# Start-up loads of the first stage: the order of the sync-queue transfers and the slots of the first up-projection weights

A Trainium2 kernel in Tile, reviewed for correctness before it was run.

## The reference

~~~python
import jax
import jax.numpy as jnp
from jax import lax
import numpy as np
D_MODEL = 1024
BATCH = 1
SEQ = 256
DEPTH = 2
GRID_W = 64
CTX_LEN = 256
N_MIXERS = 3
CHUNK = 64
EPS = 1e-6
ALPHA = (2 * DEPTH) ** 0.25
BETA = (8 * DEPTH) ** -0.25
M_INNER = 2 * D_MODEL
M_HEADS = 4
M_DV = M_INNER // M_HEADS
M_DQK = M_DV // 2
M_CONV = 3
A_HEADS = 8
A_QLORA = 384
A_KVLORA = 256
A_DNOPE = 128
A_DROPE = 64
A_DV = 128
ROPE_BASE = 10000.0
Q_BLOCK = 128
G_HEADS = 4
G_DK = D_MODEL // (2 * G_HEADS)
G_DV = D_MODEL // G_HEADS
G_RANK = 16
G_TAU = 16.0
FFN_DIM = 2816
FFN_CONV = 3
kernel_name = "hybrid_mlstm_mla_gla_convffn_trunk"
def _count(kind):
    return len(range(kind, DEPTH, N_MIXERS))
def _layer_norm(x, g, b):
    xf = x.astype(jnp.float32)
    mu = jnp.mean(xf, -1, keepdims=True)
    var = jnp.mean(jnp.square(xf - mu), -1, keepdims=True)
    return ((xf - mu) * lax.rsqrt(var + EPS)).astype(x.dtype) * g + b
def _rms_norm(x, g):
    xf = x.astype(jnp.float32)
    return (xf * lax.rsqrt(jnp.mean(jnp.square(xf), -1, keepdims=True) + EPS)).astype(x.dtype) * g
def _head_rms_norm(x, g):
    B, T, H, d = x.shape
    return _rms_norm(x, g.reshape(H, d)).reshape(B, T, H * d)
def _dwconv(x, w, b):
    k = w.shape[0]
    y = lax.conv_general_dilated(x, w[:, None, :].astype(x.dtype), (1,), [(k // 2, k // 2)],
                                 dimension_numbers=("NWC", "WIO", "NWC"),
                                 feature_group_count=x.shape[-1])
    return y + b
def _modulation(cond, w, b):
    m = jax.nn.silu(cond) @ w + b
    return jnp.split(m[:, None, :], 6, axis=-1)
def _modulate(x, shift, scale):
    return x * (1 + scale) + shift
def _axial_angles(n_tokens):
    rows = n_tokens // GRID_W
    row = jnp.repeat(jnp.arange(rows, dtype=jnp.float32), GRID_W)
    col = jnp.tile(jnp.arange(GRID_W, dtype=jnp.float32), rows)
    n_freq = A_DROPE // 4
    inv_freq = ROPE_BASE ** (-jnp.arange(n_freq, dtype=jnp.float32) / n_freq)
    return row[:, None] * inv_freq, col[:, None] * inv_freq
def _rope_half(x, ang):
    x1, x2 = jnp.split(x, 2, axis=-1)
    cos = jnp.cos(ang).astype(x.dtype)
    sin = jnp.sin(ang).astype(x.dtype)
    return jnp.concatenate([x1 * cos - x2 * sin, x2 * cos + x1 * sin], -1)
def _axial_rope(x, ang_row, ang_col):
    xr, xc = jnp.split(x, 2, axis=-1)
    return jnp.concatenate([_rope_half(xr, ang_row), _rope_half(xc, ang_col)], -1)
def _time_flip(a, direction):
    return jnp.flip(a, axis=2) if direction == 1 else a
def _two_way(scan_fn, shared_c, gates_c, shared_l, gates_l, init):
    out_c, out_l = None, None
    for d in range(2):
        args_c = [_time_flip(a, d) for a in shared_c + tuple(g[d] for g in gates_c)]
        hc, state = scan_fn(*args_c, init)
        args_l = [_time_flip(a, d) for a in shared_l + tuple(g[d] for g in gates_l)]
        hl, _ = scan_fn(*args_l, state)
        hc, hl = _time_flip(hc, d), _time_flip(hl, d)
        out_c = hc if out_c is None else out_c + hc
        out_l = hl if out_l is None else out_l + hl
    return out_c, out_l
def _mlstm_chunk_scan(q, k, v, li, lf, state):
    B, H, T, _ = q.shape
    nc = T // CHUNK
    def chunks(a):
        a = a.astype(jnp.float32)
        return jnp.moveaxis(a.reshape(B, H, nc, CHUNK, *a.shape[3:]), 2, 0)
    tril = jnp.tril(jnp.ones((CHUNK, CHUNK), bool))
    def step(carry, inp):
        C, n, m = carry
        qc, kc, vc, ic, fc = inp
        b = jnp.cumsum(fc, axis=-1)
        dmat = jnp.where(tril, b[..., :, None] - b[..., None, :] + ic[..., None, :], -jnp.inf)
        inter = b + m[..., None]
        mj = jnp.maximum(inter, jnp.max(dmat, -1))
        wmat = jnp.exp(dmat - mj[..., None]) * jnp.einsum("bhjd,bhsd->bhjs", qc, kc)
        g = jnp.exp(inter - mj)
        num = g[..., None] * jnp.einsum("bhjd,bhde->bhje", qc, C) + jnp.einsum("bhjs,bhse->bhje", wmat, vc)
        den = g * jnp.einsum("bhjd,bhd->bhj", qc, n) + jnp.sum(wmat, -1)
        h = num / jnp.maximum(jnp.abs(den), jnp.exp(-mj))[..., None]
        bl = b[..., -1]
        ds = bl[..., None] - b + ic
        m_new = jnp.maximum(bl + m, jnp.max(ds, -1))
        kw = kc * jnp.exp(ds - m_new[..., None])[..., None]
        decay = jnp.exp(bl + m - m_new)
        C = decay[..., None, None] * C + jnp.einsum("bhsd,bhse->bhde", kw, vc)
        n = decay[..., None] * n + jnp.sum(kw, axis=2)
        return (C, n, m_new), h
    state, hs = lax.scan(step, state, tuple(chunks(a) for a in (q, k, v, li, lf)))
    return jnp.moveaxis(hs, 0, 2).reshape(B, H, T, -1), state
def _mlstm_inputs(h, w_up, conv_w, conv_b, w_qk, w_v, w_gates, b_gates):
    B, T, _ = h.shape
    x_m = h @ w_up
    x_c = jax.nn.silu(_dwconv(x_m, conv_w, conv_b))
    q, k = jnp.split(x_c @ w_qk, 2, axis=-1)
    q = q.reshape(B, T, M_HEADS, M_DQK).transpose(0, 2, 1, 3)
    k = k.reshape(B, T, M_HEADS, M_DQK).transpose(0, 2, 1, 3) * (M_DQK ** -0.5)
    v = (x_m @ w_v).reshape(B, T, M_HEADS, M_DV).transpose(0, 2, 1, 3)
    gates = jnp.einsum("bti,zig->zbgt", x_c, w_gates) + b_gates[:, None, :, None]
    li = gates[:, :, :M_HEADS].astype(jnp.float32)
    lf = jax.nn.log_sigmoid(gates[:, :, M_HEADS:].astype(jnp.float32))
    return (q, k, v), (li, lf)
def _mlstm_mixer(hl, hc, need_ctx, w_up, conv_w, conv_b, w_qk, w_v, w_gates, b_gates, w_og, norm_g, w_out):
    sh_l, gt_l = _mlstm_inputs(hl, w_up, conv_w, conv_b, w_qk, w_v, w_gates, b_gates)
    sh_c, gt_c = _mlstm_inputs(hc, w_up, conv_w, conv_b, w_qk, w_v, w_gates, b_gates)
    B = hl.shape[0]
    init = (jnp.zeros((B, M_HEADS, M_DQK, M_DV), jnp.float32),
            jnp.zeros((B, M_HEADS, M_DQK), jnp.float32),
            jnp.zeros((B, M_HEADS), jnp.float32))
    s_c, s_l = _two_way(_mlstm_chunk_scan, sh_c, gt_c, sh_l, gt_l, init)
    def out(h_in, s):
        Bq, T, _ = h_in.shape
        o = jax.nn.sigmoid(h_in @ w_og).reshape(Bq, T, M_HEADS, M_DV)
        hsum = o * s.transpose(0, 2, 1, 3).astype(h_in.dtype)
        return _head_rms_norm(hsum, norm_g) @ w_out
    return out(hl, s_l), (out(hc, s_c) if need_ctx else None)
def _mla_q(h, w_dq, q_norm, w_uq, ang):
    B, T, _ = h.shape
    q = (_rms_norm(h @ w_dq, q_norm) @ w_uq).reshape(B, T, A_HEADS, A_DNOPE + A_DROPE)
    if ang is None:
        return q
    q_nope, q_rope = jnp.split(q, [A_DNOPE], axis=-1)
    return jnp.concatenate([q_nope, _axial_rope(q_rope, ang[0][:, None], ang[1][:, None])], -1)
def _mla_kv(h, w_dkv, kv_norm, w_ukv, ang):
    B, T, _ = h.shape
    ckv, k_rope = jnp.split(h @ w_dkv, [A_KVLORA], axis=-1)
    if ang is not None:
        k_rope = _axial_rope(k_rope, ang[0], ang[1])
    kv = (_rms_norm(ckv, kv_norm) @ w_ukv).reshape(B, T, A_HEADS, A_DNOPE + A_DV)
    k_nope, v = jnp.split(kv, [A_DNOPE], axis=-1)
    k = jnp.concatenate([k_nope, jnp.broadcast_to(k_rope[:, :, None], (B, T, A_HEADS, A_DROPE))], -1)
    return k, v
def _attend(q, k, v):
    s = jnp.einsum("bqhd,bkhd->bhqk", q, k).astype(jnp.float32) * ((A_DNOPE + A_DROPE) ** -0.5)
    p = jax.nn.softmax(s, axis=-1).astype(v.dtype)
    return jnp.einsum("bhqk,bkhd->bqhd", p, v)
def _blocked_attend(q, k, v):
    B, T, H, d = q.shape
    qb = q.reshape(B, T // Q_BLOCK, Q_BLOCK, H, d).transpose(1, 0, 2, 3, 4)
    o = lax.map(lambda qi: _attend(qi, k, v), qb)
    return o.transpose(1, 0, 2, 3, 4).reshape(B, T, H, -1)
def _mla_mixer(hl, hc, need_ctx, ang, w_dq, q_norm, w_uq, w_dkv, kv_norm, w_ukv, w_out):
    B, T, _ = hl.shape
    kc, vc = _mla_kv(hc, w_dkv, kv_norm, w_ukv, None)
    kl, vl = _mla_kv(hl, w_dkv, kv_norm, w_ukv, ang)
    ql = _mla_q(hl, w_dq, q_norm, w_uq, ang)
    k_all = jnp.concatenate([kc, kl], axis=1)
    v_all = jnp.concatenate([vc, vl], axis=1)
    yl = _blocked_attend(ql, k_all, v_all).reshape(B, T, -1) @ w_out
    yc = None
    if need_ctx:
        qc = _mla_q(hc, w_dq, q_norm, w_uq, None)
        yc = _attend(qc, kc, vc).reshape(B, hc.shape[1], -1) @ w_out
    return yl, yc
def _gla_chunk_scan(q, k, v, la, S):
    B, H, T, _ = q.shape
    nc = T // CHUNK
    def chunks(a):
        a = a.astype(jnp.float32)
        return jnp.moveaxis(a.reshape(B, H, nc, CHUNK, *a.shape[3:]), 2, 0)
    tril = jnp.tril(jnp.ones((CHUNK, CHUNK), bool))
    def step(S, inp):
        qc, kc, vc, ac = inp
        b = jnp.cumsum(ac, axis=-2)
        inter = jnp.einsum("bhjd,bhde->bhje", qc * jnp.exp(b), S)
        rel = jnp.where(tril[:, :, None], b[:, :, :, None, :] - b[:, :, None, :, :], -jnp.inf)
        att = jnp.sum(qc[:, :, :, None, :] * kc[:, :, None, :, :] * jnp.exp(rel), axis=-1)
        o = inter + jnp.einsum("bhjs,bhse->bhje", att, vc)
        bl = b[:, :, -1:, :]
        S = jnp.exp(bl[:, :, 0, :, None]) * S + jnp.einsum("bhsd,bhse->bhde", kc * jnp.exp(bl - b), vc)
        return S, o
    S, os_ = lax.scan(step, S, tuple(chunks(a) for a in (q, k, v, la)))
    return jnp.moveaxis(os_, 0, 2).reshape(B, H, T, -1), S
def _gla_inputs(h, w_qk, w_v, w_a1, w_a2, b_a):
    B, T, _ = h.shape
    q, k = jnp.split(h @ w_qk, 2, axis=-1)
    q = q.reshape(B, T, G_HEADS, G_DK).transpose(0, 2, 1, 3) * (G_DK ** -0.5)
    k = k.reshape(B, T, G_HEADS, G_DK).transpose(0, 2, 1, 3)
    v = (h @ w_v).reshape(B, T, G_HEADS, G_DV).transpose(0, 2, 1, 3)
    z = jnp.einsum("zbtr,zrk->zbtk", jnp.einsum("btd,zdr->zbtr", h, w_a1), w_a2) + b_a[:, None, None, :]
    la = jax.nn.log_sigmoid(z.astype(jnp.float32)) / G_TAU
    la = la.reshape(2, B, T, G_HEADS, G_DK).transpose(0, 1, 3, 2, 4)
    return (q, k, v), (la,)
def _gla_mixer(hl, hc, need_ctx, w_qk, w_v, w_r, w_a1, w_a2, b_a, norm_g, w_out):
    sh_l, gt_l = _gla_inputs(hl, w_qk, w_v, w_a1, w_a2, b_a)
    sh_c, gt_c = _gla_inputs(hc, w_qk, w_v, w_a1, w_a2, b_a)
    init = jnp.zeros((hl.shape[0], G_HEADS, G_DK, G_DV), jnp.float32)
    s_c, s_l = _two_way(_gla_chunk_scan, sh_c, gt_c, sh_l, gt_l, init)
    def out(h_in, s):
        o = _head_rms_norm(s.transpose(0, 2, 1, 3).astype(h_in.dtype), norm_g)
        return (o * jax.nn.silu(h_in @ w_r)) @ w_out
    return out(hl, s_l), (out(hc, s_c) if need_ctx else None)
def _conv_ffn(h, w_in, conv_w, conv_b, w_out):
    gate, up = jnp.split(h @ w_in, 2, axis=-1)
    return (jax.nn.silu(_dwconv(gate, conv_w, conv_b)) * up) @ w_out
def setup_inputs(seed: int = 0) -> dict:
    key = jax.random.key(seed)
    keys = iter(jax.random.split(key, 48))
    D = D_MODEL
    nA, nB, nC = _count(0), _count(1), _count(2)
    def normal(shape):
        return jax.random.normal(next(keys), shape, jnp.float32)
    def dense(shape, fan_in, scale=1.0):
        return normal(shape) * (scale * fan_in ** -0.5)
    def gain(shape):
        return 1.0 + 0.05 * normal(shape)
    def bias(shape, s=0.02):
        return s * normal(shape)
    f_bias = jnp.asarray(np.linspace(3.0, 6.0, M_HEADS), jnp.float32)
    w_ukv = dense((nB, A_KVLORA, A_HEADS, A_DNOPE + A_DV), A_KVLORA)
    w_ukv = w_ukv.at[..., A_DNOPE:].multiply(BETA).reshape(nB, A_KVLORA, A_HEADS * (A_DNOPE + A_DV))
    return {
        "x": normal((BATCH, SEQ, D)),
        "c": normal((BATCH, D)),
        "ctx": normal((BATCH, CTX_LEN, D)),
        "c_ctx": normal((D,)),
        "ada_w": dense((DEPTH, D, 6 * D), D, 0.5),
        "ada_b": bias((DEPTH, 6 * D)),
        "ln_g": gain((DEPTH, 2, D)),
        "ln_b": bias((DEPTH, 2, D)),
        "ffn_w_in": dense((DEPTH, D, 2 * FFN_DIM), D, BETA),
        "ffn_conv_w": dense((DEPTH, FFN_CONV, FFN_DIM), FFN_CONV),
        "ffn_conv_b": bias((DEPTH, FFN_DIM)),
        "ffn_w_out": dense((DEPTH, FFN_DIM, D), FFN_DIM, BETA),
        "m_w_up": dense((nA, D, M_INNER), D),
        "m_conv_w": dense((nA, M_CONV, M_INNER), M_CONV),
        "m_conv_b": bias((nA, M_INNER)),
        "m_w_qk": dense((nA, M_INNER, 2 * M_HEADS * M_DQK), M_INNER),
        "m_w_v": dense((nA, M_INNER, M_HEADS * M_DV), M_INNER, BETA),
        "m_w_gates": dense((nA, 2, M_INNER, 2 * M_HEADS), M_INNER, 0.5),
        "m_b_gates": jnp.concatenate([0.1 * normal((nA, 2, M_HEADS)),
                                      f_bias + 0.1 * normal((nA, 2, M_HEADS))], axis=-1),
        "m_w_og": dense((nA, D, M_HEADS * M_DV), D),
        "m_norm_g": gain((nA, M_HEADS * M_DV)),
        "m_w_out": dense((nA, M_HEADS * M_DV, D), M_HEADS * M_DV, BETA),
        "a_w_dq": dense((nB, D, A_QLORA), D),
        "a_q_norm": gain((nB, A_QLORA)),
        "a_w_uq": dense((nB, A_QLORA, A_HEADS * (A_DNOPE + A_DROPE)), A_QLORA),
        "a_w_dkv": dense((nB, D, A_KVLORA + A_DROPE), D),
        "a_kv_norm": gain((nB, A_KVLORA)),
        "a_w_ukv": w_ukv,
        "a_w_out": dense((nB, A_HEADS * A_DV, D), A_HEADS * A_DV, BETA),
        "g_w_qk": dense((nC, D, 2 * G_HEADS * G_DK), D),
        "g_w_v": dense((nC, D, G_HEADS * G_DV), D, BETA),
        "g_w_r": dense((nC, D, G_HEADS * G_DV), D),
        "g_w_a1": dense((nC, 2, D, G_RANK), D),
        "g_w_a2": dense((nC, 2, G_RANK, G_HEADS * G_DK), G_RANK),
        "g_b_a": bias((nC, 2, G_HEADS * G_DK), 0.1),
        "g_norm_g": gain((nC, G_HEADS * G_DV)),
        "g_w_out": dense((nC, G_HEADS * G_DV, D), G_HEADS * G_DV, BETA),
    }
def reference(x, c, ctx, c_ctx, ada_w, ada_b, ln_g, ln_b,
              ffn_w_in, ffn_conv_w, ffn_conv_b, ffn_w_out,
              m_w_up, m_conv_w, m_conv_b, m_w_qk, m_w_v, m_w_gates, m_b_gates, m_w_og, m_norm_g, m_w_out,
              a_w_dq, a_q_norm, a_w_uq, a_w_dkv, a_kv_norm, a_w_ukv, a_w_out,
              g_w_qk, g_w_v, g_w_r, g_w_a1, g_w_a2, g_b_a, g_norm_g, g_w_out):
    ang = _axial_angles(x.shape[1])
    xc = ctx
    for i in range(DEPTH):
        need_ctx = i < DEPTH - 1
        kind, j = i % N_MIXERS, i // N_MIXERS
        ml = _modulation(c, ada_w[i], ada_b[i])
        mc = _modulation(c_ctx[None, :], ada_w[i], ada_b[i])
        hl = _modulate(x, ml[0], ml[1])
        hc = _modulate(xc, mc[0], mc[1])
        if kind == 0:
            yl, yc = _mlstm_mixer(hl, hc, need_ctx, m_w_up[j], m_conv_w[j], m_conv_b[j], m_w_qk[j], m_w_v[j],
                                  m_w_gates[j], m_b_gates[j], m_w_og[j], m_norm_g[j], m_w_out[j])
        elif kind == 1:
            yl, yc = _mla_mixer(hl, hc, need_ctx, ang, a_w_dq[j], a_q_norm[j], a_w_uq[j], a_w_dkv[j],
                                a_kv_norm[j], a_w_ukv[j], a_w_out[j])
        else:
            yl, yc = _gla_mixer(hl, hc, need_ctx, g_w_qk[j], g_w_v[j], g_w_r[j], g_w_a1[j], g_w_a2[j],
                                g_b_a[j], g_norm_g[j], g_w_out[j])
        x = _layer_norm(ALPHA * x + ml[2] * yl, ln_g[i, 0], ln_b[i, 0])
        f = _conv_ffn(_modulate(x, ml[3], ml[4]), ffn_w_in[i], ffn_conv_w[i], ffn_conv_b[i], ffn_w_out[i])
        x = _layer_norm(ALPHA * x + ml[5] * f, ln_g[i, 1], ln_b[i, 1])
        if need_ctx:
            xc = _layer_norm(ALPHA * xc + mc[2] * yc, ln_g[i, 0], ln_b[i, 0])
            fc = _conv_ffn(_modulate(xc, mc[3], mc[4]), ffn_w_in[i], ffn_conv_w[i], ffn_conv_b[i], ffn_w_out[i])
            xc = _layer_norm(ALPHA * xc + mc[5] * fc, ln_g[i, 1], ln_b[i, 1])
    return x
_drawn_inputs = setup_inputs
def setup_inputs(seed=0):
    import zlib
    import numpy as np
    out = dict(_drawn_inputs(seed))
    spreads = {}
    factors = {'ada_b': 4.315,
     'ffn_conv_b': 8.0,
     'm_conv_b': 7.301,
     'm_norm_g': 8.0,
     'a_w_dq': 8.0,
     'a_q_norm': 8.0,
     'a_w_uq': 8.0,
     'a_w_dkv': 4.931,
     'a_kv_norm': 8.0,
     'a_w_ukv': 3.536,
     'a_w_out': 4.612}
    for name, (base, spread) in spreads.items():
        noise = np.random.default_rng([zlib.crc32(name.encode()), seed]).standard_normal(out[name].shape)
        drawn = base * np.exp(spread * noise) if base else spread * noise
        out[name] = jnp.asarray(drawn.astype(out[name].dtype))
    for name, factor in factors.items():
        out[name] = (out[name] * factor).astype(out[name].dtype)
    return out
~~~

## The kernel before

This version passed the check below.

Parts that the change does not touch are left out, as marked.

~~~python
import numpy as np
from contextlib import ExitStack
import concourse.bass as bass
import concourse.tile as tile
from concourse import mybir
F32 = mybir.dt.float32
F32R = mybir.dt.float32r
I32 = mybir.dt.int32
AF = mybir.ActivationFunctionType
ALU = mybir.AluOpType
AX = mybir.AxisListType
D = 1024
SEQ = 256
CTX = 256
T = SEQ + CTX
DEPTH = 2
GRID_W = 64
EPS = 1e-6
ALPHA = float((2 * DEPTH) ** 0.25)
F = 2816
NF = F // 128
H0 = 4
H1 = 8
DN, DR, DV = 128, 64, 128
ROPE_BASE = 10000.0
NEG = -1e30
CW = 1024
NB, NRAW, NU, NS = 3, 3, 31, 15
SUMS = 5
AHEAD = 8
QA, QB, QC = 2, 4, 6
VE = {1: (3, 0), 2: (3, 0), 3: (3, 0)}
ADA_U, ADA_T, ADA_Q, ADA_M, ADA_F = 1.4, 1.3, 1.6, 0.6, 1.25
NUP = 6
TAIL = {"mout": 4, "aout": 7, "fout1": 6}
WIDE = {"mout": 5, "aout": 7, "fout1": 10}
YTURN = 2
YLAST = ([("y21", j) for j in range(YTURN)] + [("yt4", j) for j in range(6)] +
# ... lines 39 to 108 left out
def _pack(i):
# ... lines 110 to 185 left out
    cl = np.tile(np.arange(GRID_W, dtype=np.float32), rows)
# ... lines 187 to 192 left out
    rope = np.stack([np.tile(cc, (1, H1)), np.tile(ss, (1, H1))], 0).astype(np.float32)
# ... lines 194 to 206 left out
class Stream:
    def __init__(self, k, ids, order, ws):
# ... lines 209 to 212 left out
        self.limit = self.n
        self.raw, self.hl, self.tags = {}, {}, {}
        self.nsum = 0
        keys = [x[0] for x in order]
        self.bufs = [(0, [("raw", NRAW)] * NRAW)]
        self.bufs.append((keys.index(("vt2", 0, 0)), [("acc", 2)] * 2 + [("ar", 2), ("ar", 2), ("ar1", 1)] + [("u", NU)] * 3 + self.bufs[0][1]))
        self.bufs.append((keys.index(("gates", 0, 0)), self.bufs[0][1]))
        self.bufs.append((keys.index(("yt2", 0, 0)), self.bufs[-1][1] + [("acc", 2)] * 2 + [("ar1", 1), ("junk", 1)] +
                          [("ar", 2)] * 2))
        self.bufs.append((keys.index(("y21", 0, YTURN)), self.bufs[-1][1][:7]))
        self.bufs.append((keys.index(("aout", 0, 0)), self.bufs[-1][1] + [("ar", 2)] * 2))
        self.y0 = keys.index(("yt2", 0, 0))
        self.slot, self.t2 = [], {}
# ... lines 226 to 236 left out
    def _room(self):
# ... lines 238 to 242 left out
        tag, _, n = self.slot[self.nl]
        return [self.tags[j] for j in self.raw].count(tag) < n
    def _load(self):
        k, j = self.k, self.nl
# ... lines 247 to 251 left out
        else:
            t = k.pool.tile([128, CW], F32, tag="u" if tag == "t2" else tag, name="raw", bufs=bufs)
# ... lines 254 to 256 left out
        elif key[0] not in ("vt2", "yt2", "yt4"):
            k.nc.sync.dma_start(t[:, :cols], self.ws[n, :, :cols])
        self.raw[j] = t
        self.tags[j] = tag
        self.nl += 1
    def _sum(self, j):
        key = self.order[j][0]
        if key[0] in ("vt1", "yt1"):
            nc, pin = self.k.nc, self.k.tc.keep_in_program_order
            t2, b11, b22, b12 = [self.raw[i][:, :self.ids[key][1]] for i in range(j - 3, j + 1)]
            pin(nc.vector.tensor_add(b22, b22, b12))
            pin(nc.vector.tensor_add(t2, b22, b11))
            pin(nc.vector.tensor_add(b12, b12, b11))
    def _split(self):
# ... lines 271 to 276 left out
        while self.nsum < min(j + SUMS, max(self.limit, j + 1)):
# ... lines 278 to 280 left out
            self.nsum += 1
        raw = self.raw.pop(j)
        if wide:
            h, l = [k.pool.tile([128, CW], F32R, tag="u", name="wu", bufs=NU) for _ in range(2)]
        else:
            w = k.pool.tile([128, 2, CW], F32R, tag="w", name="w", bufs=NB)
            h, l = w[:, 0], w[:, 1]
            self.live.append(j)
        src = raw[:, :cols]
        if key[0] == "gates":
            v = h[:, 0:512].rearrange("p (k x n) -> p k x n", x=2, n=16)
# ... lines 292 to 294 left out
        else:
# ... lines 296 to 299 left out
            if key[0] == "yt2":
                t4 = ("yt4",) + key[1:]
                k.nc.gpsimd.dma_start(src, self.ws[self.ids[t4][0], :, :cols], accum_op=ALU.add)
                self.t2[t4] = raw
        self.hl[j] = (h, l)
        self.ns += 1
# ... lines 306 to 319 left out
    def pump(self, limit):
        self.limit = min(limit, self.n)
        while self.ns < self.limit and (self.order[self.ns][1] or len(self.live) < NB):
            self._split()
    def unhold(self, key=None):
        self.kept = [i for i in self.kept if key is not None and self.order[i][0][0] != key]
class K:
    def __init__(self, tc, es, off, a):
        self.tc, self.nc, self.off, self.a = tc, tc.nc, off, a
        self.pool = es.enter_context(tc.tile_pool(name="sb", bufs=1))
        self.psp = es.enter_context(tc.tile_pool(name="ps", bufs=8, space=bass.MemoryType.PSUM))
        self.dr = es.enter_context(tc.tile_pool(name="dr", bufs=1, space=bass.MemoryType.DRAM))
        self.bg, self.bg2, self.acc2, self.late = [], [], 0, []
    def u(self, name="u", dt=F32R):
        return self.pool.tile([128, 2, 512], dt, tag="u", name=name, bufs=NU)
    def uf(self, name="uf"):
        return self.pool.tile([128, 1024], F32, tag="u", name=name, bufs=NU)
    def s2(self, name="s2"):
        return self.pool.tile([128, 512], F32, tag="s2", name=name, bufs=NS)
    def hf(self, name="hf"):
        return self.pool.tile([128, 2, 256], F32R, tag="s2", name=name, bufs=NS)
    def ps(self, name="ps"):
        return self.psp.tile([128, 512], F32, tag="ps", name=name)
    def tiny(self, n, name):
        return self.pool.tile([128, n], F32, tag="tiny%d" % n, name=name, bufs=6 if n < 8 else 4 if n < 16 else 2)
    def mm3(self, out, w, x, start, stop):
        mm = self.nc.tensor.matmul
        mm(out, w[0], x[0], start=start, stop=False)
        mm(out, w[0], x[1], start=False, stop=False)
        mm(out, w[1], x[0], start=False, stop=stop)
    def split(self, hi, lo, src):
        self.nc.scalar.copy(hi, src)
        self.nc.vector.tensor_sub(lo, src, hi)
    def smc(self, name):
        o, n = self.off[name]
        return self.sm[:, o:o + n]
    def step(self, q):
        if q:
            try:
                next(q[0])
            except StopIteration:
                q.pop(0)
    def tick(self, n=1, n2=0):
        for _ in range(n):
            self.step(self.bg)
        self.acc2 += n2
        while self.acc2 >= 1:
            self.step(self.bg2)
            self.acc2 -= 1
    def take_late(self):
        self.bg, self.late = self.bg + self.late, []
    def drain(self):
        while self.bg:
            self.step(self.bg)
    def setup(self):
        nc, p = self.nc, self.pool
        a = self.a
        self.sm = p.tile([128, a["sm"].shape[1]], F32, name="sm")
        nc.sync.dma_start(self.sm[:, :32], a["sm"][:, :32])
        b1 = self.smc("ada_b")[:, 8:16]
        nc.vector.tensor_scalar(b1, b1, 1.0, None, op0=ALU.add)
        jp = p.tile([128, 128], I32, tag="s2", name="jp", bufs=NS)
        nc.gpsimd.iota(jp, pattern=[[1, 128]], base=0, channel_multiplier=-1)
        self.ident = p.tile([128, 128], F32, name="ident")
        nc.vector.tensor_scalar(self.ident, jp, 0.0, None, op0=ALU.is_equal)
        self.mask = p.tile([128, 2, 128], F32, name="mask")
        nc.vector.tensor_scalar(self.mask[:, 0], jp, 0.0, NEG, op0=ALU.is_gt, op1=ALU.mult)
        nc.vector.tensor_scalar(self.mask[:, 1], jp, 0.0, NEG, op0=ALU.is_lt, op1=ALU.mult)
        self.k1 = p.tile([128, 1], F32, name="k1")
        nc.vector.memset(self.k1, 1.0)
        self.zero = p.tile([128, 512], F32R, tag="s2", name="zero", bufs=NS)
        nc.vector.memset(self.zero.bitcast(F32), 0.0)
        self.keps = p.tile([128, 1], F32, name="keps")
        nc.vector.memset(self.keps, EPS)
        self.cond = p.tile([128, 8, 2], F32, name="cond")
        nc.scalar.activation(self.cond.rearrange("p a b -> p (a b)"), self.smc("cond"), AF.Silu)
        self.condr = p.tile([128, 8, 4], F32R, name="condr")
        self.split(self.condr[:, :, 0:2], self.condr[:, :, 2:4], self.cond)
        self.mod0 = p.tile([128, 2, 8, 2], F32, name="mod0")
        self.modc = {(0, c): self.mod0[:, c] for c in range(2)}
        self.gd = {}
        self.adav = p.tile([128, 32], F32, name="adav")
        nc.vector.memset(self.adav, 0.0)
        for l in range(2):
            for c in (3, 4) if l == 0 else (0, 1, 3, 4):
                self.modc[l, c] = p.tile([128, 8, 2], F32, name="mod%d%d" % (l, c))
            for c in (2, 5):
                self.gd[l, c] = self.dr.tile([2, D], F32, name="gd%d%d" % (l, c))
    def ada_hi(self, f, h):
        hi, lo = [self.pool.tile([128, 1024], F32R, tag="u", name="adas", bufs=NU) for _ in range(2)]
        self.nc.scalar.copy(hi, self.adaw[f, h])
        self.adas[f, h] = hi, lo
    def ada_lo(self, f, h):
        hi, lo = self.adas[f, h]
        self.nc.vector.tensor_sub(lo, self.adaw.pop((f, h)), hi)
    def ada_split(self, f, h):
        self.ada_hi(f, h)
        self.ada_lo(f, h)
    def ada_rows(self, f):
        nc = self.nc
        self.adap[f] = pr = self.ps("adar")
        for k in range(8):
            c = slice((k % 4) * 256, (k % 4 + 1) * 256)
            for x in self.adas[f, k // 4]:
                nc.tensor.matmul(pr[0:4, 0:256], self.condr[:, k, :], x[:, c],
                                 start=k == 0 and x is self.adas[f, 0][0], stop=k == 7 and x is self.adas[f, 1][1])
        del self.adas[f, 0], self.adas[f, 1]
    def ada_copy(self, f):
        self.adar[f] = r = self.s2("adarow")
        self.nc.scalar.copy(r[0:4, 0:256], self.adap[f][0:4, 0:256])
    def ada_T(self, f):
        r = self.adar.pop(f)
        for i in range(2):
            self.nc.tensor.transpose(self.adap[f][:, 256 + 4 * i:260 + 4 * i], r[0:4, i * 128:(i + 1) * 128],
                                     self.ident[0:4, 0:4])
    def ada_cols(self, f):
        nc = self.nc
        t = self.tiny(4, "adt").rearrange("p (c b) -> p c b", c=2)
        p = self.adap.pop(f)[:, 256:264].rearrange("p (c b) -> p c b", c=2)
        b = self.smc("ada_b").rearrange("p (c f) -> p c f", c=2)[:, :, f:f + 1].to_broadcast([128, 2, 2])
        nc.vector.tensor_tensor(t, p[:, :, 2:4], b, op=ALU.add)
        nc.vector.tensor_tensor(self.mod0[:, :, f, :], p[:, :, 0:2], t, op=ALU.add)
    def ada_bg(self, l, c, k0, k1, nconds):
        nc = self.nc
        if c in (2, 5):
            v = self.adav
            col = v[:, 0:8 * nconds].rearrange("p (j k) -> p k j", k=8)
        else:
            col = self.modc[l, c][:, :, 0:nconds]
        for k in range(k0, k1):
            w = self.art.pop(0)
            self.ar_load()
            for j in range(nconds):
                o = self.pool.tile([128, 1024], F32, tag="junk", name="junk", bufs=1)
                self.gate(col[0:1, k, j:j + 1])
                nc.vector.scalar_tensor_tensor(o, w, 1.0, self.bc[j], op0=ALU.mult, op1=ALU.mult,
                                               accum_out=col[:, k, j:j + 1])
                yield
        b = self.smc("ada_c")[:, 48 * l + 8 * c + k0:48 * l + 8 * c + k1].unsqueeze(2).to_broadcast([128, k1 - k0, nconds])
        col = col[:, k0:k1]
        nc.vector.scalar_tensor_tensor(col, col, 1.0 if c in (1, 4) else 0.0, b, op0=ALU.add, op1=ALU.add)
        if c in (2, 5):
            t = self.pool.tile([128, 32], F32, tag="adat", name="adat", bufs=1)
            nc.vector.transpose(t, v)
            for q in range(4):
                nc.sync.dma_start(self.gd[l, c].rearrange("j (k q i) -> q (j k) i", q=4, i=32)[q, 0:8 * nconds],
                                  t[32 * q:32 * q + 8 * nconds])
    def gate(self, ap):
        self.nc.scalar.copy(ap, self.st.last[0:1, 0:1].bitcast(F32))
    def ar_load(self):
        if self.arq:
            l, c, k = self.arq.pop(0)
            w = self.pool.tile([128, 1024], F32, tag=("ar", "ar", "ar1")[self.nar % 3], name="ar", bufs=(2, 2, 1)[self.nar % 3])
            self.nar += 1
            self.nc.sync.dma_start(w, self.a["adaT"][l, c, k])
            self.art.append(w)
    def ada_all(self, items):
        nc = self.nc
        self.bc = []
        for j in range(2):
            r = self.pool.tile([128, 1024], F32, tag="acc", name="bc", bufs=2)
            self.gate(r[0:1, 0:1])
            nc.sync.dma_start(r, self.a["crow"][j:j + 1, :].to_broadcast([128, 1024]))
            self.bc.append(r)
        self.arq = [(l, c, k) for l, c, k0, k1 in items for k in range(k0, k1)]
        self.art, self.nar = [], 0
        for _ in range(2):
            self.ar_load()
        for _ in range(2):
            yield
        for r in self.bc:
            nc.scalar.activation(r, r, AF.Silu)
        yield
        for l, c, k0, k1 in items:
            yield from self.ada_bg(l, c, k0, k1, 2 if l == 0 or c < 2 else 1)
        self.bc = None
    def mod_tile(self, k):
        nc = self.nc
        sh, sc = self.modc[0, 0], self.modc[0, 1]
        x = self.xT[k]
        for g in range(2):
            c = 1 - g
            v = x[:, g * 256:(g + 1) * 256]
            if g == 0:
                nc.vector.tensor_scalar(v, v, sc[:, k, c:c + 1], sh[:, k, c:c + 1], op0=ALU.mult, op1=ALU.add)
            else:
                nc.scalar.activation(v, v, AF.Identity, bias=sh[:, k, c:c + 1], scale=sc[:, k, c:c + 1])
    def h_split(self, k):
        h = self.u("hT")
        self.split(h[:, 0, :], h[:, 1, :], self.xT[k])
        self.hT.append(h)
    def start_up(self):
        nc, st = self.nc, self.st
        self.hT = []
        self.xcd = self.dr.tile([16, 128, 512], F32, name="xcd")
        self.xmd = self.dr.tile([16, 128, 512], F32, name="xmd")
        self.t2d = {(p, j): self.dr.tile([128, 1024], F32, name="t2d") for p in range(2) for j in range(4)}
        self.xA, self.x1, self.xc, self.xcr = {}, {}, [], []
        w, raws = [], []
        self.adaw, self.adas, self.adap, self.adar, self.xT = {}, {}, {}, {}, []
        for f in range(8):
            for h in range(2):
                t = self.uf("adaw")
                nc.sync.dma_start(t, self.a["adaf"][f, h])
                self.adaw[f, h] = t
            x = self.s2("xT")
            nc.sync.dma_start(x, self.a["tokT"][f])
            self.xT.append(x)
            r = self.pool.tile([128, 1024], F32, tag="raw", name="raw0", bufs=NRAW)
            nc.sync.dma_start(r[:, :NUP * 128], st.ws[st.ids["upf", f, 0][0], :, :NUP * 128])
            raws.append(r)
            if f == 0:
                nc.sync.dma_start(self.sm[:, 32:], self.a["sm"][:, 32:])
        def wsplit(f):
            t = self.pool.tile([128, 2, CW], F32R, tag="w", name="w", bufs=NB)
            n = NUP * 128
            self.split(t[:, 0, :n], t[:, 1, :n], raws[f][:, :n])
            w.append(t)
        ps = [self.ps("up") for _ in range(NUP)]
        def part(f, ms):
            for m in ms:
                c = slice(m * 128, (m + 1) * 128)
                self.mm3(ps[m], (w[f][:, 0, c], w[f][:, 1, c]), (self.hT[f][:, 0], self.hT[f][:, 1]), f == 0, f == 7)
        def warm(n):
            for _ in range(n):
                nc.tensor.matmul(ps[-1], self.zero[:, 0:128], self.zero, start=True, stop=True)
        def mod(f, n=None):
            self.ada_cols(f)
            self.mod_tile(f)
            h = self.u("hT")
            nc.scalar.copy(h[:, 0], self.xT[f])
            if n is not None:
                self.ada_lo(n, 1)
            nc.vector.tensor_sub(h[:, 1], self.xT[f], h[:, 0])
            self.hT.append(h)
        e = mybir.EngineType
        with self.tc.manual_schedule(engines={e.PE, e.DVE, e.Activation}):
            self.ada_split(0, 0)
            self.ada_split(0, 1)
            self.ada_rows(0)
            self.ada_copy(0)
            warm(2)
            self.ada_T(0)
            warm(6)
            wsplit(0)
            mod(0)
            self.ada_split(1, 0)
            self.ada_split(1, 1)
            part(0, range(NUP))
            self.ada_rows(1)
            self.ada_copy(1)
            self.ada_split(2, 0)
            self.ada_hi(2, 1)
            self.ada_T(1)
            mod(1, 2)
            wsplit(1)
            wsplit(2)
            self.ada_rows(2)
            for f in range(1, 8):
                if f < 7:
                    self.ada_copy(f + 1)
                if f < 6:
                    self.ada_split(f + 2, 0)
                    self.ada_hi(f + 2, 1)
                part(f, range(2))
                if f < 7:
                    self.ada_T(f + 1)
                    mod(f + 1, f + 2 if f < 6 else None)
                if f < 6:
                    wsplit(f + 2)
                part(f, range(2, NUP))
                if f < 6:
                    self.ada_rows(f + 2)
                if f == 6:
                    st.pump(10)
        self.ps_up = ps
    def conv(self, ps, w3, b, tmp, n):
        nc = self.nc
        nseg = n // 256
        nc.scalar.activation(tmp[:, :n], ps[:, :n], AF.Identity, bias=b, scale=w3[1])
        t3 = tmp[:, :n].rearrange("p (s t) -> p s t", s=nseg)
        p3 = ps[:, :n].rearrange("p (s t) -> p s t", s=nseg)
        nc.vector.scalar_tensor_tensor(t3[:, :, 1:256], p3[:, :, 0:255], w3[0], t3[:, :, 1:256],
                                       op0=ALU.mult, op1=ALU.add)
        nc.vector.scalar_tensor_tensor(t3[:, :, 0:255], p3[:, :, 1:256], w3[2], t3[:, :, 0:255],
                                       op0=ALU.mult, op1=ALU.add)
        nc.scalar.activation(tmp[:, :n], tmp[:, :n], AF.Silu)
    def up_evac(self, m, ps):
        mcw, mcb = self.smc("mcw"), self.smc("mcb")
        raw = self.s2("xr")
        self.nc.scalar.copy(raw, ps)
        j = m // 2
        if m % 2:
            xm = self.u("xm")
            self.split(xm[:, 0], xm[:, 1], ps)
            self.xA[2, j], self.xA[3, j] = xm[:, :, 0:256], xm[:, :, 256:512]
        else:
            self.x1[j] = xm = self.u("x1")
            self.split(xm[:, 0, 0:256], xm[:, 1, 0:256], ps[:, 0:256])
            self.xA[1, j] = xm[:, :, 0:256]
        self.nc.gpsimd.dma_start(self.xmd[m], raw)
        tmp = self.s2("cv")
        self.conv(ps, [mcw[:, j * 16 + m:j * 16 + m + 1] for j in range(3)], mcb[:, m:m + 1], tmp, 512)
        self.nc.gpsimd.dma_start(self.xcd[m], tmp)
    def w_up(self):
        st = self.st
        first = list(enumerate(self.ps_up))
        self.ps_up = None
        for m in range(NUP, 16):
            for _ in range(1 if m == NUP else 2):
                if first:
                    self.up_evac(*first.pop(0))
            st.limit = st.n
            w = st.use(("up", m, 0))
            ps = self.ps("up")
            for k in range(8):
                c = slice(k * 128, (k + 1) * 128)
                self.mm3(ps, (w[0][:, c], w[1][:, c]), (self.hT[k][:, 0], self.hT[k][:, 1]), k == 0, k == 7)
            self.up_evac(m, ps)
            self.tick(0, ADA_U)
    def xc_load(self, k):
        pin = self.tc.keep_in_program_order
        if k < 16:
            x = self.s2("xcr")
            pin(self.nc.scalar.dma_start(x, self.xcd[k]))
            self.xcr.append(x)
        if len(self.xcr) > 3 or k >= 16:
            x = self.xcr.pop(0)
            u = self.u("xc")
            pin(self.nc.scalar.copy(u[:, 0], x))
            self.nc.vector.tensor_sub(u[:, 1], x, u[:, 0])
            self.xc.append(u)
    def tokmm(self, key, s, x, evac, each=None):
        st = self.st
        nk = len(x)
        pss = [self.ps("tok") for _ in range(4)]
        for c in range(nk // 2):
            w = st.use((key, s, c))
            for kk in range(2):
                k = 2 * c + kk
                for t in range(4):
                    ts = slice(t * 128, (t + 1) * 128)
                    cs = slice(kk * 512, (kk + 1) * 512)
                    self.mm3(pss[t], (x[k][:, 0, ts], x[k][:, 1, ts]), (w[0][:, cs], w[1][:, cs]),
                             k == 0, k == nk - 1)
            self.tick(1, ADA_T)
            if each is not None:
                each(s, c)
        for t in range(4):
            evac(s, t, pss[t])
    def w_og(self):
        self.od = self.dr.tile([H0, 4, 128, 512], F32, name="od")
        def evac(s, t, ps):
            o = self.s2("o")
            self.nc.scalar.activation(o, ps, AF.Sigmoid)
            self.nc.scalar.dma_start(self.od[s, t], o)
        for s in range(4):
            self.tokmm("og", s, self.hT, evac)
        self.hT = None
    def x_sums(self):
        nc = self.nc
        a, b = slice(0, 256), slice(256, 512)
        r = {}
        def load(j):
            r[j] = [self.s2("xs1"), self.s2("xs2")]
            for i in range(2):
                nc.gpsimd.dma_start(r[j][i], self.xmd[2 * j + i])
        load(0)
        load(1)
        yield
        for j in range(8):
            x1, x2 = r.pop(j)
            nc.vector.tensor_sub(x2[:, b], x1[:, b], x2[:, b])
            nc.vector.tensor_sub(x1[:, b], x1[:, a], x1[:, b])
            nc.vector.tensor_sub(x1[:, a], x2[:, b], x1[:, a])
            nc.vector.tensor_add(x2[:, a], x2[:, a], x1[:, a])
            yield
            if j < 6:
                load(j + 2)
            u = self.u("s23")
            self.split(u[:, 0], u[:, 1], x1)
            self.xA["S2", j], self.xA["S3", j] = u[:, :, a], u[:, :, b]
            u = self.x1.pop(j)
            self.split(u[:, 0, b], u[:, 1, b], x2[:, b])
            self.xA["S1", j] = u[:, :, b]
            if j % 2 == 0:
                u4 = self.u("s4")
            c = (a, b)[j % 2]
            self.split(u4[:, 0, c], u4[:, 1, c], x2[:, a])
            self.xA["S4", j] = u4[:, :, c]
            yield
    def w_v(self):
        nc, st, A = self.nc, self.st, self.xA
        self.vd = self.dr.tile([H0, 4, 128, 512], F32, name="vd")
        def prod(ps, a, w, h, j):
            for b in range(2):
                ts = slice(b * 128, (b + 1) * 128)
                cs = slice(h * 512, (h + 1) * 512)
                self.mm3(ps[b], (a[:, 0, ts], a[:, 1, ts]), (w[0][:, cs], w[1][:, cs]), j == 0, j == 7)
        def pair(name):
            return [self.ps(name) for _ in range(2)]
        def put(s, t, v):
            nc.gpsimd.dma_start(self.vd[s, t], v)
        for p in range(2):
            p6, p1, p7, p5 = [pair("tok") for _ in range(4)]
            for i in range(4):
                for name, ps, x in (("vt2", p6, "S2"), ("v11", p1, 1), ("vt3", p7, "S3"), ("vt1", p5, "S1")):
                    w = st.use((name, p, i))
                    for h in range(2):
                        prod(ps, A[x, 2 * i + h], w, h, 2 * i + h)
                    self.tick(1)
                    if p == 1 and (name == "vt1" or i and name == "v11"):
                        self.xc_load(len(self.xc) + len(self.xcr))
            u1, u3, u4 = [], [], []
            for b in range(2):
                u = self.s2("u1")
                nc.scalar.copy(u, p1[b])
                u1.append(u)
                u = self.s2("u2")
                nc.vector.tensor_tensor(u, p6[b], u1[b], op=ALU.add)
                u4.append(u)
            for b in range(2):
                u = self.s2("u3")
                nc.vector.tensor_tensor(u, p7[b], u4[b], op=ALU.add)
                u3.append(u)
            for b in range(2):
                v = self.s2("v")
                nc.vector.tensor_tensor(v, p5[b], u3[b], op=ALU.subtract)
                nc.vector.tensor_tensor(u4[b], p5[b], u4[b], op=ALU.subtract)
                put(2 * p + 1, 2 + b, v)
            p2, p4, p3 = pair("tok"), pair("tok"), pair("tok")
            for i in range(4):
                for name, ps, x in (("v21", p2, 2), ("vt4", p4, 3), ("v22", p3, "S4")):
                    w = st.use((name, p, i))
                    for h in range(2):
                        prod(ps, A[x, 2 * i + h], w, h, 2 * i + h)
                    self.tick(1)
# ... lines 757 to 776 left out
    def gate_chain(self, gp):
# ... lines 778 to 780 left out
        R = slice(0, 64)
        sel = self.pool.tile([32, 128], F32R, tag="s2", name="sel", bufs=NS)
# ... lines 783 to 819 left out
        self.ad = self.dr.tile([2, 4, 512], F32, name="ad")
# ... lines 821 to 830 left out
        self.gcol = self.pool.tile([128, 2, 4, 64], F32, tag="s2", name="gcol", bufs=NS)
# ... lines 832 to 850 left out
    def s_mm(self, h):
# ... lines 852 to 867 left out
        S = []
# ... lines 869 to 873 left out
    def head(self, h, S, big=False):
# ... lines 875 to 885 left out
        P = []
        for g in range(3):
            jbs = [0, 1] if g == 0 else [g + 1]
            if big:
                w = self.uf("W")
                W = [w[:, 0:512], w[:, 512:1024]]
            else:
                W = [self.s2("W0"), self.s2("W1")]
# ... lines 894 to 923 left out
            R = self.tiny(4, "R")
# ... lines 925 to 1078 left out
    def ln_mod_cols(self, ln, l, c, cond):
        nc = self.nc
        A = self.tiny(8, "lnA")
        B = self.tiny(8, "lnB")
# ... lines 1083 to 1214 left out
    def act_sums(self, j, x1, x2):
# ... lines 1216 to 1219 left out
        if j % 2 == 0:
            self.fd.append(self.dr.tile([128, 3, 512], F32, name="fd"))
# ... lines 1222 to 1488 left out
    def rope_load(self):
        self.ropet = []
        for t in range(2):
            r = self.pool.tile([128, 2, 512], F32, tag="ar", name="rope", bufs=2)
            self.nc.sync.dma_start(r, self.a["rope"][:, t * 128:(t + 1) * 128, :].rearrange("a p f -> p a f"))
            self.ropet.append((r[:, 0], r[:, 1]))
    def mla(self, hc, context, ctx_T, residual):
# ... lines 1496 to 1547 left out
        def rotary(i):
# ... lines 1549 to 1553 left out
            u = self.pool.tile([128, 512], F32R, tag="s2", name="qrT", bufs=NS)
# ... lines 1555 to 1557 left out
        def scores(h):
            Ps = []
            for t in range(2):
# ... lines 1561 to 1569 left out
                P = self.s2("P1")
# ... lines 1571 to 1576 left out
        def trans(h, Ps):
            PT = []
# ... lines 1579 to 1612 left out
        for t in range(2):
            r = self.s2("qr")
            self.rope_rows(r, pss[t], t, 512)
            u = self.pool.tile([128, H1, 2, 64], F32R, tag="u", name="qrs", bufs=NU)
# ... lines 1617 to 1649 left out
def build(tc, off, a, out):
    es = ExitStack()
    with es:
# ... lines 1653 to 1669 left out
        S = None
        tt = None
        k.hn = {}
        for h in range(H0):
# ... lines 1674 to 1685 left out
            S = k.s_mm(h)
# ... lines 1687 to 1703 left out
        x1d = k.dr.tile([4, 128, D], F32, name="x1d")
        gb = {}
        h0 = [k.u("h0") for _ in range(8)]
        def after0(pss, xr, gate, g, ln, l, c, dst, xdst):
            cond = 1 - g
            A, B = k.ln_mod_cols(ln, l, c, cond)
# ... lines 1710 to 1738 left out
        x2d = k.dr.tile([2, 128, D], F32, name="x2d")
# ... lines 1740 to 1746 left out
        def ctx_T():
            hcu.extend([k.u("hc") for _ in range(4)])
            for _ in k.ln_T(z[0:2], *k.ln_mod_cols(1, 1, 0, 1), hc, True):
                pass
        with tc.manual_schedule(engines={mybir.EngineType.PE}):
            z, context = k.w_fout0(x1d, kv0, lat_T, hl)
            att = k.mla(hc, context, ctx_T, k.ln_x(1, z[2:4], [x2d[0], x2d[1]]))
# ... lines 1754 to 1770 left out
        x3d = k.dr.tile([2, 128, D], F32, name="x3d")
# ... lines 1772 to 1774 left out
        k.drain()
        with tc.issue_after(k.lv.ins), tc.issue_after(k.la.ins):
            st.pump(fi + QC)
        st.limit = st.n
# ... lines 1779 to 1792 left out
def kernel(**inputs):
# ... lines 1794 to 1799 left out
    for n, v in arrays.items():
        feeds["in_" + n] = v
        aps[n] = nc.dram_tensor("in_" + n, v.shape, mybir.dt.from_np(v.dtype), kind="ExternalInput").ap()
    out = nc.dram_tensor("out_0_dram", (SEQ, D), F32, kind="ExternalOutput").ap()
    with tile.TileContext(nc) as tc:
        build(tc, off, aps, out)
    r = _run(nc, [feeds], core_ids=[0])
    return r.results[0]["out_0_dram"].reshape(1, SEQ, D)
~~~

## The change

The start-up phase streams the modulation weights, the transposed tokens and the first slice of the up-projection weights while the first matmuls run. The change puts the sync engine into the manually scheduled region and issues the eight groups of loads there, so that the transfers leave in exactly the written order. The weight tiles of groups 3 and 4 borrow the two idle "ar" slots, so five of these tiles can be in flight before the first split has freed one. Arithmetic and layouts stay as they were.

~~~diff
--- before.py
+++ after.py
@@ -516,17 +516,18 @@
         self.t2d = {(p, j): self.dr.tile([128, 1024], F32, name="t2d") for p in range(2) for j in range(4)}
         self.xA, self.x1, self.xc, self.xcr = {}, {}, [], []
         w, raws = [], []
         self.adaw, self.adas, self.adap, self.adar, self.xT = {}, {}, {}, {}, []
-        for f in range(8):
+        def load(f):
             for h in range(2):
                 t = self.uf("adaw")
                 nc.sync.dma_start(t, self.a["adaf"][f, h])
                 self.adaw[f, h] = t
             x = self.s2("xT")
             nc.sync.dma_start(x, self.a["tokT"][f])
             self.xT.append(x)
-            r = self.pool.tile([128, 1024], F32, tag="raw", name="raw0", bufs=NRAW)
+            tag, bufs = ("ar", 2) if f in (3, 4) else ("raw", NRAW)
+            r = self.pool.tile([128, 1024], F32, tag=tag, name="raw0", bufs=bufs)
             nc.sync.dma_start(r[:, :NUP * 128], st.ws[st.ids["upf", f, 0][0], :, :NUP * 128])
             raws.append(r)
             if f == 0:
                 nc.sync.dma_start(self.sm[:, 32:], self.a["sm"][:, 32:])
@@ -552,9 +553,11 @@
                 self.ada_lo(n, 1)
             nc.vector.tensor_sub(h[:, 1], self.xT[f], h[:, 0])
             self.hT.append(h)
         e = mybir.EngineType
-        with self.tc.manual_schedule(engines={e.PE, e.DVE, e.Activation}):
+        with self.tc.manual_schedule(engines={e.PE, e.DVE, e.Activation, e.SP}):
+            for f in range(8):
+                load(f)
             self.ada_split(0, 0)
             self.ada_split(0, 1)
             self.ada_rows(0)
             self.ada_copy(0)
~~~

## The check

The check is the build for the chip, then a run in the instruction-level simulator with its race detector on. The run must end, and the outputs must be finite and agree with the reference within bounds. The ways it can end:

A. it passes
B. a data race: two accesses to the same memory (SBUF, PSUM or DRAM) that nothing orders, a PSUM bank conflict among them
C. a semaphore race: a wait that different increments can meet, or an increment or clear that is not ordered with a wait and can change what the wait sees
D. deadlock or hang: instructions wait on each other for ever, whether the build finds the cycle, the simulator stops, or the run times out
E. NaN or inf turns up in an output or on the way
F. wrong values: finite, but they differ from the reference by more than the check allows
G. a read of memory that was never written or still holds another tile's data, or an access out of bounds
H. the build refuses the kernel: no space, an operand or instruction that the hardware rules do not allow, or a check of the builder such as low-precision accumulation
I. the chip stops the program with an error

## The review, before the run

**Slots against the pinned sync order (least trusted).** Before, SP was not in `manual_schedule`. A load waiting for a slot could be passed by later loads that were ready. With `e.SP` in the set, the SP queue follows code order: for each f, `adaw(f,0)`, `adaw(f,1)`, `xT`, `raw0`. The Trainium skill ("DMA: Bandwidth & Descriptors") says a DMA's semaphore wait is held on the issuing sequencer, so a blocked load stops every load behind it.

Slots of the weight tiles:
- f = 0, 1, 2 take the three "raw" slots (`NRAW` = 3).
- f = 3, 4 take the two "ar" slots.
- f = 5 is the fourth "raw" tile. It needs a release, and the first comes from `wsplit(0)`, which reads `raws[0]` on ACT and DVE.

So SP stops at the weight load of f = 5. Four "u" tiles are still unwritten behind it: `adaw(6,0)`, `adaw(6,1)`, `adaw(7,0)` and `adaw(7,1)`.

To reach `wsplit(0)`, ACT must first run `ada_split(0, 0)`. Its `self.nc.scalar.copy(hi, self.adaw[f, h])` is the first write of a new tile with `tag="u"`. Tiles of one tag get their slots in the order in which the code first writes them, and all 16 `adaw` tiles come before this `hi`. The copy must therefore wait until the load of `adaw(7,1)` has been placed.

This closes a cycle:
- `hi(0,0)` waits in the "u" order for `adaw(6..7)`.
- `adaw(6,0)` is behind the f = 5 weight load in pinned SP order.
- That load waits for a "raw" slot, freed first by `wsplit(0)`.
- `wsplit(0)` is behind `ada_split(0, 0)` in pinned ACT and DVE order.

Free "u" space does not help. Sixteen `adaw` tiles fit in `NU` = 31 with 15 over, so the obstacle is order and not capacity. The "s2" tag has the same shape: `xT[6]` and `xT[7]` come before the first `adarow`, which `ada_copy(0)` writes ahead of `wsplit(0)`.

The older code needed a release for f = 3 in the same way, but its unpinned `adaw` and `xT` loads could go ahead of the waiting weight load. The two "ar" slots only move the stop from f = 3 to f = 5. Eight slots would be needed, or the loads of f = 5 to 7 would have to be written after the splits that free their slots, with their `adaw` and `xT` tiles then falling later in the tag order too.

**If the tag order did not bind.** SP would resume after `wsplit(0)`, then `wsplit(1)` and `wsplit(2)`. `ada_split(6, 0)` is reached in trip f = 4 and `wsplit(5)` in trip f = 3, both after those splits. Engine order alone has no cycle, so the verdict rests on the tag order.

**Checked and found safe.**
- "ar" tiles: shape `[128, 1024]` F32 and `bufs=2` agree with `ar_load` and `rope_load`. Their readers are `wsplit(3)` and `wsplit(4)`, and later users come after start-up in code order.
- `raws[f]`: only columns `:NUP * 128` = 768 are written, and `wsplit` reads the same 768.
- `st.pump(10)` at f = 6: its sync loads follow `load(7)`. The "raw" tiles of f = 5, 6, 7 are split in trips 3, 4, 5. `_room` permits a load only when the tag count is below its limit.
- "w" slots: the two splits of the pump can wait for `part(5)` and `part(6)`, whose inputs are all produced earlier, so no cycle there.
- `sm[:, 32:]` still goes out in group f = 0.
- PSUM: bank use and start/stop flags are unchanged.
- Data ordering: dependencies between loads and readers are still tracked per tile, so no race is added.
- Numerics: the same operations on the same operands.

The failure should appear at build time, as a scheduler that can place no further instruction.

Chances: A 0.18, B 0.01, C 0.01, D 0.75, E 0.01, F 0.01, G 0.01, H 0.02, I 0.00.

Forecast: D

## The result

The version deadlocked.

~~~text
DeadlockException: Deadlock detected!
Tile raw0_162 (needed by I-163, InstDMACopy from kernel.py::530) is waiting for a slot of tag 'raw' of pool 'sb' (bufs=3); all of that tag's slots are held by raw0_121, raw0_130, raw0_138.
Tile ar_731 (needed by I-732, InstDMACopy from kernel.py::474) is waiting for a slot of tag 'ar' (without tag= or offset=, a tile's tag is its name) of pool 'sb' (bufs=2); all of that tag's slots are held by raw0_146, raw0_154.
Tile ar_1115 (needed by I-1116, InstDMACopy from kernel.py::474) is waiting for a slot of tag 'ar1' of pool 'sb' (bufs=1); all of that tag's slots are held by ar_869.
If the tiles on a line above must be live at the same time, raise bufs= for their tag or give some of them another tag.
  line 1807, in kernel: with tile.TileContext(nc) as tc:
~~~

## The repair

A later version passed the same check. Against the failing version:

~~~diff
--- before.py
+++ after.py
@@ -530,18 +530,20 @@
             nc.sync.dma_start(r[:, :NUP * 128], st.ws[st.ids["upf", f, 0][0], :, :NUP * 128])
             raws.append(r)
             if f == 0:
                 nc.sync.dma_start(self.sm[:, 32:], self.a["sm"][:, 32:])
         def wsplit(f):
             t = self.pool.tile([128, 2, CW], F32R, tag="w", name="w", bufs=NB)
             n = NUP * 128
             self.split(t[:, 0, :n], t[:, 1, :n], raws[f][:, :n])
             w.append(t)
+            if f < 3:
+                load(f + 5)
         ps = [self.ps("up") for _ in range(NUP)]
         def part(f, ms):
             for m in ms:
                 c = slice(m * 128, (m + 1) * 128)
                 self.mm3(ps[m], (w[f][:, 0, c], w[f][:, 1, c]), (self.hT[f][:, 0], self.hT[f][:, 1]), f == 0, f == 7)
         def warm(n):
             for _ in range(n):
                 nc.tensor.matmul(ps[-1], self.zero[:, 0:128], self.zero, start=True, stop=True)
         def mod(f, n=None):
@@ -549,19 +551,19 @@
             self.mod_tile(f)
             h = self.u("hT")
             nc.scalar.copy(h[:, 0], self.xT[f])
             if n is not None:
                 self.ada_lo(n, 1)
             nc.vector.tensor_sub(h[:, 1], self.xT[f], h[:, 0])
             self.hT.append(h)
         e = mybir.EngineType
         with self.tc.manual_schedule(engines={e.PE, e.DVE, e.Activation, e.SP}):
-            for f in range(8):
+            for f in range(5):
                 load(f)
             self.ada_split(0, 0)
             self.ada_split(0, 1)
             self.ada_rows(0)
             self.ada_copy(0)
             warm(2)
             self.ada_T(0)
             warm(6)
             wsplit(0)
~~~

## Which parts matter

Each of these was run through the same check:

- only the part of the repair at lines 539 to 539 (from `ps = [self.ps("up") for _ in range(NUP)]`) of the failing version: deadlocked, as before

## Why

**The lines.** The change puts `e.SP` into `manual_schedule` and writes `for f in range(8): load(f)` ahead of every split. Each `load(f)` issues `adaw(f,0)`, `adaw(f,1)`, `xT` and `raw0` on the sync queue, now in pinned order.

**Which load stops.** In order of creation the report's weight tiles are raw0_121, 130, 138, 146, 154 and 162. The steps are 9, 8, 8, 8, 8; trip f = 0 has one extra transfer, `sm[:, 32:]`. So they are f = 0 to 5, and raw0_162 is f = 5.

By `tag, bufs = ("ar", 2) if f in (3, 4) else ("raw", NRAW)`, f = 0, 1, 2 fill the three "raw" slots and f = 3, 4 the two "ar" slots. The report's holders are exactly these. Trip 5 needs a fourth "raw" slot.

**Code order.** The holders (loads 0, 1, 2) come first, the waiter (load 5) later in the same loop, and the releases only after the loop. The first release is `wsplit(0)`, which reads `raws[0]`. So load 5 waits for `wsplit(0)`.

**Why `wsplit(0)` cannot run.** Ahead of it in pinned ACT order stands `ada_split(0, 0)`, whose `self.nc.scalar.copy(hi, self.adaw[f, h])` is the first write of a new "u" tile. Tiles of one tag are first written in code order, and all sixteen `adaw` tiles come before this `hi`. `adaw(6,0)` to `adaw(7,1)` stand behind the f = 5 weight load in the pinned sync order. That closes the cycle. "u" still has free slots, since 16 of 31 would be used; the obstacle is order.

In the passing version load 3 also lacked a slot, but SP was not pinned, so later `adaw` and `xT` loads could be placed first.

**The other report lines** are consequences. ar_731, from `ar_load`, waits for the slots of loads 3 and 4. Their readers, `wsplit(3)` and `wsplit(4)`, stand after the blocked splits. ar_1115 waits for ar_869, an earlier tile from `ar_load` that holds the single "ar1" slot and whose own readers, by inference, are stuck too.

**The repair.** `for f in range(5)` leaves in the opening loop exactly the loads that have slots (3 + 2). `if f < 3: load(f + 5)` in `wsplit` writes loads 5, 6 and 7 after the split that frees a "raw" slot. Now `hi(0,0)` follows only `adaw` up to (4,1), and no weight load on the sync queue before that one waits. This is a cure: each release now precedes its waiter in code.

Both lines are needed. The `wsplit` line alone deadlocked, because the loop still issued load 5 ahead of every split. `range(5)` alone was not run. By the code, `ada_split(5, 0)` in trip f = 3 would then find no `adaw[5, 0]`. The repair leaves the SP pin and the "ar" slots in place.

**Not settled.** The report prints only slot waits. The order wait on "u" is inferred; "s2" has the same shape through `xT` and the first `adarow`. A pin that holds the listed engines in one joint order would fail and be cured alike. Removing only `e.SP`, or only the "ar" borrowing, was not run.

## On a chip

No program came out of the build, so nothing reached a chip. As read from the code, the engine queues alone hold no cycle: `wsplit(0)` needs none of the loads behind the blocked one, so the wait rests on the builder's slot placement. Nothing shown says that a chip would hang on these queues.

## The review in hindsight

The forecast D was right, and so was the place. The deciding step was counting weight tiles against slots: "f = 5 is the fourth "raw" tile. It needs a release, and the first comes from `wsplit(0)`". The report names the same waiter and holders. The review also named the cure that was later used: loads 5 to 7 written after the splits that free their slots. Its other remedy, "Eight slots would be needed", was not run and is too strong on the review's own reading: with seven, the weight load of f = 7 would wait with no `adaw` or `xT` load behind it.

One supporting step was weak. It took a skill statement on semaphore waits at the issuing sequencer and concluded "so a blocked load stops every load behind it". The deadlock is over slots at build time, where the pin supplies the order. The report also goes against the broad form: ar_869 already holds its slot, so a later sync load from `ar_load` was placed while load 5 was not.

The review listed the later "ar" users as safe because they "come after start-up in code order". That is true of code order, and their appearance in the report is only a consequence. The "u" order on which it rested its verdict fits the result, though no printed line shows it.

## What to carry to other kernels

When an engine's queue is newly pinned to code order, walk that queue and count each tag's tiles against `bufs`. At each tile without a free slot, check that its releasing reader does not depend on the blocked instruction or on anything behind it. Include the order of first writes within every shared tag, since a tag with free slots can still hold a reader back. Extra slots may merely move the stopping point, here by the count from f = 3 to f = 5, so repeat the check at the new one.
